# A change to a kernel

A Trainium2 kernel in Tile. Each change is traced through the code before it is run; then its result is given, and at the end why.

## The inputs

From the reference program:

~~~python
D_MODEL = 1024
BATCH = 1
SEQ = 256
DEPTH = 1
CHUNK = 64
Q_BLOCK = 128
MLA_HEADS = 8
Q_LORA = 384
KV_LORA = 256
NOPE_DIM = 64
ROPE_DIM = 32
V_DIM = 64
ROPE_THETA = 10000.0
POOL_WIDTH = 512
POOL_WINDOWS = (2, 4, 8, 16)
N_POOL_GROUPS = len(POOL_WINDOWS)
POOL_GROUP_DIM = POOL_WIDTH // N_POOL_GROUPS
MEM_LEN = 256
MEM_HEADS = 4
MEM_HEAD_DIM = D_MODEL // MEM_HEADS
N_GROUPS = 4
EXPERTS_PER_GROUP = 8
N_EXPERTS = N_GROUPS * EXPERTS_PER_GROUP
EXPERT_FF = 256
TOP_K = 2
EPS = 1e-6
IN_SPLITS = tuple(int(v) for v in np.cumsum([Q_LORA, KV_LORA, ROPE_DIM, POOL_WIDTH, D_MODEL]))
IN_COLS = Q_LORA + KV_LORA + ROPE_DIM + POOL_WIDTH + 2 * D_MODEL
DEPTH_2 = 2
GRID_W = 64
HEAD_DIM = 64
A_Q_HEADS = 8
A_KV_HEADS = 2
A_GROUP = A_Q_HEADS // A_KV_HEADS
B_HEADS = 4
B_V_DIM = 2 * HEAD_DIM
A_WIDTH = A_Q_HEADS * HEAD_DIM
B_WIDTH = B_HEADS * B_V_DIM
A_Q_COLS = A_Q_HEADS * HEAD_DIM
A_KV_COLS = A_KV_HEADS * HEAD_DIM
B_QK_COLS = 2 * B_HEADS * HEAD_DIM
N_BRANCH = 2
def setup_inputs(seed=0):
    out = dict(first_inputs(seed))
    for name, value in second_inputs(seed + 1).items():
        if name != "x":
            out[name + "_2"] = value
    return out
def setup_inputs(seed=0):
    import zlib
    import numpy as np
    out = dict(_drawn_inputs(seed))
    spreads = {}
    factors = {'mix_norm_g': 4.214,
     'q_norm_g': 8.0,
     'kv_norm_g': 7.362,
     'xattn_norm_g': 8.0,
     'mem_norm_g': 7.152,
     'b_router_group': 8.0,
     'b_router_expert': 4.045,
     'final_norm_g': 3.037,
     'ada_b_2': 4.83,
     'norm_g_2': 7.346,
     'qk_g_2': 8.0,
     'lam_p_2': 3.19,
     'subln_g_2': 38.707,
     'b_gate_2': 51.074,
     'final_g_2': 8.304}
    for name, (base, spread) in spreads.items():
        noise = np.random.default_rng([zlib.crc32(name.encode()), seed]).standard_normal(out[name].shape)
        drawn = base * np.exp(spread * noise) if base else spread * noise
        out[name] = __import__('jax').numpy.asarray(drawn.astype(out[name].dtype))
    for name, factor in factors.items():
        out[name] = (out[name] * factor).astype(out[name].dtype)
    return out
~~~

## The kernel

This version passes the check below. Parts that the changes do not touch are left out, as marked.

~~~python
import math
from contextlib import ExitStack
import numpy as np
import concourse.bass as bass
import concourse.tile as tile
from concourse import mybir
from concourse.bass import ds
F32 = mybir.dt.float32
F32R = mybir.dt.float32r
I32 = mybir.dt.int32
AF = mybir.ActivationFunctionType
ALU = mybir.AluOpType
AX = mybir.AxisListType
PSUM = bass.MemoryType.PSUM
P = 128
D = 1024
S = 256
NT = 2
KD = D // P
# ... lines 20 to 25 left out
CAP = 32
# ... lines 27 to 39 left out
def _constants():
# ... lines 41 to 45 left out
    iota = np.broadcast_to(np.arange(CAP, dtype=np.float32), (P, CAP))
    down = np.broadcast_to(np.arange(8, 0, -1, dtype=np.float32), (P, 8))
    blk = np.zeros((P, NGRP, 32), np.float32)
    for j in range(NGRP):
        blk[p, j, EPG * j + p // CAP] = 1.0
    c["moe"] = np.concatenate([tri, iota, blk.reshape(P, -1), down], axis=1)
# ... lines 52 to 72 left out
    row = np.repeat(np.arange(rows), 64) - rows // 2
    col = np.tile(np.arange(64), rows) - 32
    ang = np.stack([row, col], axis=1).astype(np.float32)[:, :, None] * inv[None, None, :]
# ... lines 76 to 98 left out
_ROWS = [
# ... lines 100 to 104 left out
    ("final_norm_g", 1024, lambda i: i["final_norm_g"]),
    ("ffn_norm_g", 1024, lambda i: i["ffn_norm_g"]),
    ("final_g", 1024, lambda i: i["final_g_2"]),
    ("b_router", 36, lambda i: np.concatenate([i["b_router_group"].reshape(-1), i["b_router_expert"].reshape(-1)])),
# ... lines 109 to 128 left out
class Stream:
# ... lines 130 to 134 left out
        self.live = {"raw": 0, "hi": 0, "lo": 0}
# ... lines 136 to 142 left out
        p.raw = K.wpool.tile([P, PIECE], F32, name="w", tag=tag, bufs=self.cap[tag])
# ... lines 144 to 148 left out
        p.hi = K.wpool.tile([P, PIECE], F32R, name="whi", tag="hi", bufs=N_HI)
# ... lines 150 to 153 left out
        p.lo = K.wpool.tile([P, PIECE], F32R, name="wlo", tag="lo", bufs=N_HI)
        K.nc.vector.tensor_sub(p.lo[:, : p.n], p.raw[:, : p.n], p.hi[:, : p.n].bitcast(F32))
        self.live[p.tag] -= 1
        p.raw = None
# ... lines 158 to 160 left out
        order, live, cap = self.order, self.live, self.cap
# ... lines 162 to 214 left out
            self.pos += 1
        p = self.order[self.pos]
        assert p.key == key, (p.key, key)
        self.pump(self.pos)
        self._run_deferred()
        assert (p.raw if p.kind == "R" else p.lo) is not None
        self.pos += 1
        return p
    def done(self, *ps):
        for p in ps:
            if p.kind == "S":
                self.live["hi"] -= 1
                self.live["lo"] -= 1
            else:
                self.live[p.tag] -= 1
            p.raw = p.hi = p.lo = None
        self.pump()
    def _ada(self, p):
        _, l, m, i = p.key
        self.K.ada_piece(l, m, i, p.raw)
        self.live[p.tag] -= 1
        p.raw = None
        if i == KD - 1:
            self.deferred.append((self.clock + 2, (l, m), lambda: self.K.ada_finish(l, m)))
    def ada_need(self, l, m):
        if (l, m) not in self.ada_done:
            if self.rec:
                self.order.append(Piece(("need", l, m), "N", 0, None))
                for i in range(KD):
                    p = Piece(("ada", l, m, i), "A", PIECE, None)
                    self._load(p, "raw")
                    self._ada(p)
            else:
                at = next((i for i, p in enumerate(self.order) if p.key == ("ada", l, m, KD - 1)))
                if self.i_lo <= at:
                    self.pump(at)
            self._run_deferred((l, m))
        return self.ada_done[(l, m)]
def _ada_src(l, m, i):
    return lambda inp: inp["ada_w_2"][l][i * P:(i + 1) * P, m * D:(m + 1) * D]
def plan(order):
    seq = [p for p in order if p.kind != "N"]
    need = {}
    n = 0
    for p in order:
        if p.kind == "N":
            need[p.key[1:]] = n
        else:
            n += 1
    first = next(i for i, p in enumerate(seq) if p.key[0] == "ffn")
    moe = next(i for i, p in enumerate(seq) if p.kind == "R")
    vecs = sorted(need)
    at = []
    early = vecs[:ADA_EARLY]
    k = 0
    tot = KD * len(early)
    for l, m in early:
        for i in range(KD):
            at.append((8 + (moe - 16 - 8) * (k + 1) / tot, (l, m, i)))
            k += 1
    late = vecs[ADA_EARLY:]
    end = need[vecs[-1]] - 24
    tot = KD * len(late)
    k = 0
    for l, m in late:
        for i in range(KD):
            at.append((first + 12 + (end - first - 12) * (k + 1) / tot, (l, m, i)))
            k += 1
    cap = len(seq)
    for i in reversed(range(len(at))):
        l, m, q = at[i][1]
        cap = min(cap, need[(l, m)] - 8 - (KD - 1 - q), at[i][0])
        at[i] = (cap, at[i][1])
    out = []
    j = 0
    for i, p in enumerate(seq):
        while j < len(at) and at[j][0] <= i:
            l, m, q = at[j][1]
            out.append(Piece(("ada", l, m, q), "A", PIECE, _ada_src(l, m, q)))
            j += 1
        out.append(Piece(p.key, p.kind, p.n, p.src))
    assert j == len(at)
    return out
ADA_EARLY = 6
class Kernel:
    def __init__(self, ctx, tc, aps, order, stop=None):
        self.tc, self.nc, self.a, self.stop = tc, tc.nc, aps, stop
        self.ctx = ctx
        e = ctx.enter_context
        self.cpool = e(tc.tile_pool(name="cpool", bufs=1))
        self.wpool = e(tc.tile_pool(name="wpool", bufs=1))
        self.psum = e(tc.tile_pool(name="psum", bufs=1, space=PSUM))
        self._tags = {}
        self.S = Stream(self, order)
        self.noff = 0
        self.order_off = {}
        self._filler, self._filled = [], 0
        self._later = []
    def piece_ap(self, p):
        if self.S.rec:
            return self.a["w"][0: P * p.n].rearrange("(p n) -> p n", p=P)
        if p.kind == "R":
            return self.a["wm"][p.off][:, : p.n]
        return self.a["w"][p.off: p.off + P * p.n].rearrange("(p n) -> p n", p=P)
    def ct(self, shape, dt=F32, name="c", tag=None, bufs=1):
        return self.cpool.tile(shape, dt, name=name, tag=tag or name, bufs=bufs)
    def ps(self, tag, name="ps"):
        bufs = {"acc": 4, "mm": 2, "tr": 2}[tag]
        return self.psum.tile([P, 512], F32, name=name, tag=tag, bufs=bufs)
    def row(self, dst, name, off=0, n=None):
        n = ROW_W[name] if n is None else n
        r = self.a["rows"]
        self.nc.scalar.dma_start(dst, bass.AP(tensor=r.tensor, offset=r.offset + ROW_OFF[name] + off,
                                              ap=[[0, P], [1, n]]))
    def gcol(self, name, i=0, n=1):
        o = COL_OFF[name] + i
        return self.cols[:, o: o + n]
    def mm3(self, out, xh, xl, wh, wl, start, stop):
        mm = self.nc.tensor.matmul
        mm(out, lhsT=xh, rhs=wh, start=start, stop=False)
        mm(out, lhsT=xh, rhs=wl, start=False, stop=False)
        mm(out, lhsT=xl, rhs=wh, start=False, stop=stop)
    def tr(self, out, in_):
        k = in_.shape[0]
        self.nc.tensor.transpose(out, in_, self.ident[:k, :k])
    def rsqrt(self, y, v, t, scale, n=1):
        V = self.nc.vector
        b2 = -((scale / 2) ** (1 / 3))
        b1 = (-b2 / 2) ** (1 / 3)
        b0 = -((b1 / 2) ** (1 / 3))
        magic = 1.5 * 2 ** 23 * (127 - 0.0450466) + 2 ** 23 * math.log2(-b0) - 2 ** 31
        V.tensor_scalar(y.bitcast(I32), v.bitcast(I32), -0.5, float(np.float32(magic)), op0=ALU.mult, op1=ALU.add)
        for b in (b0, b1, b2):
            if n == 1:
                V.scalar_tensor_tensor(t, y, v, y, op0=ALU.mult, op1=ALU.mult)
            else:
                V.tensor_tensor(t, y, y, op=ALU.mult)
                V.tensor_tensor(t, t, v, op=ALU.mult)
            V.scalar_tensor_tensor(y, t, -3.0 * b * b, y, op0=ALU.add, op1=ALU.mult)
    def small(self, n=1, name="sm"):
        return self.cpool.tile([P, 16], F32, name=name, tag="small", bufs=24)[:, :n]
    def ss(self, dst, src, scale=1.0):
        junk = self.ct([P, 512], mybir.dt.bfloat16, name="junk")
        self.nc.scalar.activation(junk[:, : src.shape[1]], src, AF.Square, scale=scale, accum_out=dst)
    def stat(self):
        return self.cpool.tile([P, 16], F32, name="stat", tag="small", bufs=24)
    def rstd(self, st, width, two=True):
        V = self.nc.vector
        if two:
            V.tensor_scalar(st[:, 2:3], st[:, 0:1], st[:, 1:2], EPS * width, op0=ALU.add, op1=ALU.add)
        else:
            V.tensor_scalar(st[:, 2:3], st[:, 0:1], EPS * width, None, op0=ALU.add)
        self.rsqrt(st[:, 3:4], st[:, 2:3], st[:, 4:5], math.sqrt(width))
        return st[:, 3:4]
    def split_T(self, hi, lo, src, gain=None):
        A, V = self.nc.scalar, self.nc.vector
        if gain is None:
            A.activation(hi, src, AF.Copy)
            V.tensor_sub(lo, src, hi.bitcast(F32))
        else:
            A.activation(hi, src, AF.Identity, scale=gain)
            V.scalar_tensor_tensor(lo, src, gain, hi.bitcast(F32), op0=ALU.mult, op1=ALU.subtract)
    def transpose_split(self, hi, lo, src, kts, t, k0=0):
        for b in range(0, kts, 4):
            n = min(4, kts - b)
            o = self.ps("tr")
            for k in range(n):
# ... lines 382 to 400 left out
    def dense(self, name, hi, lo, kt, width, src, evac, cb=512, tag="acc", outer=None, mid=None, pre=None, post=None):
# ... lines 402 to 456 left out
    def ada_piece(self, l, m, i, raw):
        V = self.nc.vector
        if i == 0:
            self.ada_acc = self.ct([P, D], name="adaacc", bufs=2)
# ... lines 461 to 467 left out
    def ada_finish(self, l, m):
        nc = self.nc
        acc = self.ada_accs.pop((l, m))
        if m % 3 == 2:
            r = self.ct([P, D], name="growt", tag="grow", bufs=3)
            self.row(r, "ada_b", (l * 9 + m) * D, D)
            for h in range(2):
                o = self.ps("tr")
                nc.tensor.matmul(o, lhsT=self.ones, rhs=acc[:, h * 512:(h + 1) * 512], start=True, stop=True)
                nc.vector.tensor_add(r[:, h * 512:(h + 1) * 512], r[:, h * 512:(h + 1) * 512], o)
        else:
            r = self.ct([P, KD], name="acolt", tag="acol", bufs=6)
            o = self.ps("tr")
            for k in range(KD):
                nc.tensor.matmul(o[:, k: k + 1], lhsT=acc[:, k * P:(k + 1) * P], rhs=self.ones[:, 0:1],
                                 start=True, stop=True)
            nc.vector.tensor_add(r, o[:, :KD], self.gcol("ada_b", (l * 9 + m) * 8, 8))
# ... lines 485 to 489 left out
        return self.cpool.tile([P, D], dt, name=name, tag="xs", bufs=2)
    def gain_row(self, name):
        r = self.ct([P, D], name="growt", tag="grow", bufs=3)
        self.row(r, name)
        return r
    def build(self):
        nc = self.nc
        a = self.a
        A = nc.scalar
        self.h = [self.ct([P, D], name=f"h{t}") for t in range(NT)]
        self.cst = self.ct([P, 256], name="cst")
        self.ident, self.ones = self.cst[:, 0:128], self.cst[:, 128:256]
        self.cols = self.ct([P, NCOL], name="cols")
        self.xh = self.ct([P, KD, S], F32R, name="xh")
        self.xl = self.ct([P, KD, S], F32R, name="xl")
        self.ada_accs = {}
        self.c_act = self.ct([P, 8], name="c_act")
        nc.sync.dma_start(self.h[0], a["x"][0:P, :])
        n1 = NormGain(self, "mix_norm_g")
# ... lines 509 to 520 left out
        for f in (self.mixer, self.cross, self.moe, self.block2):
# ... lines 522 to 530 left out
    def mixer(self, nrm):
        nc, a = self.nc, self.a
        A, V, T = nc.scalar, nc.vector, nc.tensor
        nxt = None
        with self.phase("mix1") as pool:
# ... lines 536 to 541 left out
            self.row(kvrow, "kv_norm_g")
            self.row(qrow, "q_norm_g")
            pos = self.ct([P, 2], I32, name="pos")
            invf = self.ct([P, 16], name="invf")
            A.dma_start(pos, a["pos"])
            A.dma_start(invf, a["invf"])
            cs = self.ct([P, 2, 2, 16], name="cs")
            rs = nrm.rs
            def tables():
                posf = self.small(2)
                V.tensor_copy(posf, pos)
                ang = self.ct([P, 2, 16], name="ang")
                for t in range(NT):
                    V.tensor_scalar(ang[:, t], invf, posf[:, t: t + 1], None, op0=ALU.mult)
                kk = self.ct([P, 2, 16], name="kk")
# ... lines 557 to 594 left out
            self.run(self.dense("w_kv", self.xh, self.xl, 8, 288, lambda i: w_in(i)[:, 384:672], kvz_ev, cb=288,
                                mid=lambda: nrm.post(1)))
# ... lines 597 to 619 left out
            for t in range(NT):
                kr = kvz[:, t, 256:288].unsqueeze(1)
                o = self.ct([P, 2, 1, 16], name="ro", bufs=2)
# ... lines 623 to 682 left out
                        o = self.ps("tr")
# ... lines 684 to 714 left out
                    o = self.ps("tr")
# ... lines 716 to 725 left out
                ov = self.ps("tr")
# ... lines 727 to 753 left out
            yT = lambda t: self.transpose_split(self.xh, self.xl, ga[t], KD, t)
            self.run(self.dense("w_ab", OT[0], OT[1], 4, 1024, lambda i: i["w_attn_branch"][0], ab_ev, outer=2, post=yT))
            nxt = NormGain(self, "xattn_norm_g")
            self.run(self.dense("w_mo", self.xh, self.xl, 8, 1024, lambda i: i["w_mix_out"][0], self.res_ev(0.5),
                                mid=lambda: yT(1), pre=nxt.pre, post=nxt.post))
            self.flush()
        return nxt
# ... lines 761 to 765 left out
    def cross(self, nrm):
        nc, a = self.nc, self.a
        A, V, T = nc.scalar, nc.vector, nc.tensor
        with self.phase("cross") as pool:
# ... lines 770 to 772 left out
                return pool.tile(shape, F32, name=name, tag="pt", bufs=5)
            mem = s8([P, 2, D], name="mem")
            for t in range(NT):
                A.dma_start(mem[:, t], a["mem"][t * P:(t + 1) * P, :])
            mrow = self.gain_row("mem_norm_g")
            mT = [s8([P, KD, S], F32R, name="mT") for _ in range(2)]
            mrs = [None, None]
            rs = nrm.rs
            mkT = s8([P, KD, S], name="mkT")
            mv = s8([P, 2, D], name="mv")
            def mem_T(t):
                st = self.stat()
                for b in range(2):
                    self.ss(st[:, b:b + 1], mem[:, t, b * 512:(b + 1) * 512])
                V.tensor_tensor(mem[:, t], mem[:, t], mrow, op=ALU.mult)
                mrs[t] = self.rstd(st, D)
                self.defer(1, lambda: self.transpose_split(mT[0], mT[1], mem[:, t], KD, t))
            def to_T(dst, src, t, b):
                o = self.ps("tr")
                for k in range(4):
                    self.tr(o[:, k * P:(k + 1) * P], src[:, k * P:(k + 1) * P])
                V.tensor_copy(dst[:, 4 * b:4 * b + 4, t * P:(t + 1) * P], o.rearrange("p (k c) -> p k c", k=4))
            def T_ev(dst, r, blk):
                def f(t, b, o):
                    k = pt([P, 512], "zT")
                    A.activation(k, o, AF.Identity, scale=r[t])
                    self.defer(2, lambda: to_T(dst, k, t, blk))
                return f
            def v_ev(blk):
                def f(t, b, o):
                    A.activation(mv[:, t, blk * 512:(blk + 1) * 512], o, AF.Identity, scale=mrs[t])
                return f
            qT = s8([P, KD, S], name="qT")
            def proj(b):
                sl = slice(b * 512, (b + 1) * 512)
                sv = slice(D + b * 512, D + (b + 1) * 512)
                return [
                    self.dense(f"w_xq{b}", self.xh, self.xl, 8, 512, lambda i: i["w_xq"][0][:, sl], T_ev(qT, rs, b),
                               mid=(lambda: nrm.post(1)) if b == 0 else None),
                    self.dense(f"w_xk{b}", mT[0], mT[1], 8, 512, lambda i: i["w_xkv"][0][:, sl], T_ev(mkT, mrs, b)),
                    self.dense(f"w_xv{b}", mT[0], mT[1], 8, 512, lambda i: i["w_xkv"][0][:, sv], v_ev(b)),
                ]
            p0 = proj(0)
            self.defer(2, lambda: mem_T(0))
            self.defer(3, lambda: mem_T(1))
            for g in p0:
                self.run(g)
            self._filler = proj(1)
            SC = 1.0 / math.sqrt(256.0)
            OO = s8([P, 2, 4, S], name="OO")
            def scores(hp, t):
                sc = self.ps("mm")
                for u in range(2):
                    for k in range(2):
                        c = 4 * hp + 2 * u + k
                        T.matmul(sc[:, u * S:(u + 1) * S], lhsT=qT[:, c, t * P:(t + 1) * P], rhs=mkT[:, c, :],
                                 start=(k == 0), stop=(k == 1))
                mx = self.small(4, "mx")
                V.tensor_reduce(mx[:, 0:2], sc.rearrange("p (u c) -> p u c", u=2), axis=AX.X, op=ALU.max)
                V.tensor_scalar(mx[:, 0:2], mx[:, 0:2], -SC, None, op0=ALU.mult)
                p = pt([P, 2, S], "p")
                for u in range(2):
                    A.activation(p[:, u], sc[:, u * S:(u + 1) * S], AF.Exp, bias=mx[:, u:u + 1], scale=SC,
                                 accum_out=mx[:, 2 + u:3 + u])
                rc = self.small(2, "rc")
                V.reciprocal(rc, mx[:, 2:4])
                return p, rc
            def values(hp, t, p, rc):
                o = self.ps("tr")
                for u in range(2):
                    for k in range(2):
                        self.tr(o[:, (2 * u + k) * P:(2 * u + k + 1) * P], p[:, u, k * P:(k + 1) * P])
                pT = pt([P, 2, 2, P], "pT")
                V.tensor_copy(pT, o.rearrange("p (u k c) -> p u k c", u=2, k=2))
                self.fill(1)
                ov = self.ps("tr")
                for u in range(2):
                    hd = 2 * hp + u
                    for k in range(2):
                        T.matmul(ov[:, u * S:(u + 1) * S], lhsT=pT[:, u, k], rhs=mv[:, k, hd * S:(hd + 1) * S],
# ... lines 853 to 858 stand in the diff
                self.fill(2)
                values(0, t, *p)
                self.fill(1)
            self.fill_all()
            self.flush()
            wo = {}
            def xo_get(q, b):
                wo[q, b] = self.S.get(("w_xo", q, b), "S", PIECE,
                                      lambda i: _kp(i["w_xo"][0][q * 256:(q + 1) * 256, b * 512:(b + 1) * 512]))
            def part(t, b, kh, o):
                for q in (2 * kh, 2 * kh + 1):
                    if t == 0:
                        xo_get(q, b)
                    p = wo[q, b]
                    for k in range(2):
                        kt = 2 * q + k
                        sk = (slice(None), kt, slice(t * P, (t + 1) * P))
                        sl = slice(k * 512, (k + 1) * 512)
                        self.mm3(o, self.xh[sk], self.xl[sk], p.hi[:, sl], p.lo[:, sl], kt == 0, kt == KD - 1)
                    if t == 1:
                        self.S.done(p)
            def oT(hp, t):
                o = self.ps("tr")
                src = OO[:, t].rearrange("p h c -> p (h c)")
                for k in range(4):
# ... lines 884 to 890 stand in the diff
            for b in range(2):
                part(0, b, 0, acc[b])
            values(1, 0, *p)
            p = scores(1, 1)
            oT(1, 0)
            oT(0, 1)
            for b in range(2):
                part(0, b, 1, acc[b])
                self.res_ev(1.0)(0, b, acc[b])
                nxt.pre(0, b)
            values(1, 1, *p)
            oT(1, 1)
        def tail():
            for b in range(2):
                o = self.ps("acc", "xo")
                for kh in range(2):
                    part(1, b, kh, o)
                    yield
                self.res_ev(1.0)(1, b, o)
                nxt.pre(1, b)
        nxt.tail = tail()
        return nxt
    def moe(self, nrm):
        nc, a, S_ = self.nc, self.a, self.S
        A, V, T = nc.scalar, nc.vector, nc.tensor
        E = 32
        with ExitStack() as es:
            pool = es.enter_context(self.phase("moe"))
            def one(shape, dt=F32, name="m", bufs=1):
# ... lines 920 to 935 stand in the diff
            xnT = x8([P, KD, S], name="xnT")
            xn, rs = nrm.xs, nrm.rs
            G = x8([P, 2, E, CAP], F32R, name="G")
            cw = one([P, 2, E + 1], name="cw")
            cwo = one([P, 2, E], name="cwo")
            msk = one([P, 2, E], F32R, name="msk")
            rts = [one([P, 128], name="rt", bufs=2) for _ in range(NT)]
            def route(t):
                lgo = self.ps("mm")
                for b in range(2):
                    o = self.ps("tr")
                    for k in range(4):
                        kt = 4 * b + k
                        self.tr(o[:, k * P:(k + 1) * P], xn[t][:, kt * P:(kt + 1) * P])
                    A.activation(xnT[:, 4 * b:4 * b + 4, t * P:(t + 1) * P], o.rearrange("p (k c) -> p k c", k=4), AF.Copy)
                for k in range(KD):
                    T.matmul(lgo[:, :36], lhsT=xnT[:, k, t * P:(t + 1) * P], rhs=wr[:, k], start=(k == 0), stop=(k == KD - 1))
                w = rts[t]
                lg, sel, ex = w[:, 0:36], w[:, 36:44], w[:, 44:76].rearrange("p (g e) -> p g e", g=4)
                ohg, key, oh1, oh2, sl2 = w[:, 76:80], w[:, 80:88], w[:, 88:96], w[:, 96:104], w[:, 104:112]
                sc = w[:, 112:128]
                V.scalar_tensor_tensor(lg, lgo[:, :36], rs[t], br, op0=ALU.mult, op1=ALU.add)
                def first_max(oh, x, n, m):
                    V.tensor_reduce(m, x, axis=AX.X, op=ALU.max)
                    V.scalar_tensor_tensor(key[:, :n], x, m, down[:, :n], op0=ALU.is_equal, op1=ALU.mult)
                    V.tensor_reduce(sc[:, 15:16], key[:, :n], axis=AX.X, op=ALU.max)
                    V.tensor_scalar(oh, key[:, :n], sc[:, 15:16], None, op0=ALU.is_equal)
                first_max(ohg, lg[:, 0:4], 4, sc[:, 0:1])
                V.tensor_scalar(sc[:, 1:2], sc[:, 0:1], -1.0, None, op0=ALU.mult)
                A.activation(sc[:, 4:8], lg[:, 0:4], AF.Exp, bias=sc[:, 1:2], accum_out=sc[:, 2:3])
                V.tensor_tensor(ex, lg[:, 4:36].rearrange("p (g e) -> p g e", g=4),
                                ohg.unsqueeze(2).to_broadcast([P, 4, 8]), op=ALU.mult)
                V.tensor_reduce(sel, ex.rearrange("p g e -> p e g"), axis=AX.X, op=ALU.add)
                first_max(oh1, sel, 8, sc[:, 8:9])
                V.scalar_tensor_tensor(sl2, oh1, -3.0e38, sel, op0=ALU.mult, op1=ALU.add)
                first_max(oh2, sl2, 8, sc[:, 9:10])
                gb = ohg.unsqueeze(2).to_broadcast([P, 4, 8])
                V.tensor_add(sel, oh1, oh2)
                V.tensor_tensor(msk[:, t].rearrange("p (g e) -> p g e", g=4), gb,
                                sel.unsqueeze(1).to_broadcast([P, 4, 8]), op=ALU.mult)
                V.tensor_tensor(sc[:, 10:11], sc[:, 9:10], sc[:, 8:9], op=ALU.subtract)
                A.activation(sc[:, 11:12], sc[:, 10:11], AF.Exp)
                V.scalar_tensor_tensor(sc[:, 12:13], sc[:, 11:12], 1.0, sc[:, 2:3], op0=ALU.add, op1=ALU.mult)
                V.reciprocal(sc[:, 13:14], sc[:, 12:13])
                V.scalar_tensor_tensor(key, oh2, sc[:, 11:12], oh1, op0=ALU.mult, op1=ALU.add)
                V.tensor_scalar(key, key, sc[:, 13:14], None, op0=ALU.mult)
                V.tensor_tensor(cw[:, t, :E].rearrange("p (g e) -> p g e", g=4), gb,
                                key.unsqueeze(1).to_broadcast([P, 4, 8]), op=ALU.mult)
                A.activation(cw[:, t, E:], rs[t], AF.Copy)
            hi = [self.xh.rearrange("p k s -> p (k s)")[:, t * D:(t + 1) * D] for t in range(NT)]
            lo = [self.xl.rearrange("p k s -> p (k s)")[:, t * D:(t + 1) * D] for t in range(NT)]
            for _ in range(MOE_R0):
                next(nrm.tail)
            with self.tc.high_priority(MOE_RP):
                route(0)
            self.run(nrm.tail)
            with self.tc.high_priority(MOE_RP):
                route(1)
            for t in range(NT):
                A.activation(hi[t], xn[t], AF.Copy)
                V.tensor_sub(lo[t], xn[t], hi[t].bitcast(F32))
            rko = self.ps("acc", "rk")
            T.matmul(rko[:, 0:32], lhsT=trr, rhs=msk[:, 0], start=True, stop=True)
            T.matmul(rko[:, 32:64], lhsT=onr, rhs=msk[:, 0], start=True, stop=False)
            T.matmul(rko[:, 32:64], lhsT=trr, rhs=msk[:, 1], start=False, stop=True)
            T.matmul(rko[:, 64:96], lhsT=onr, rhs=msk[:, 0], start=True, stop=False)
            T.matmul(rko[:, 64:96], lhsT=onr, rhs=msk[:, 1], start=False, stop=True)
            rk = one([P, 2, E], name="rk2")
            off = one([P, 2, E], name="off")
            V.tensor_scalar(off, msk.bitcast(F32), -1000.0, 1000.0, op0=ALU.mult, op1=ALU.add)
            V.tensor_tensor(rk, rko[:, 0:64].rearrange("p (t e) -> p t e", t=2), off, op=ALU.add)
            total = one([P, 1], name="total")
            V.tensor_reduce(total, rko[:, 64:96], axis=AX.X, op=ALU.max)
            Gr = G.rearrange("p t e s -> p t (e s)")
            Gf = G.bitcast(F32).rearrange("p t e s -> p t (e s)")
            xg = []
            def overflow():
                cnti = one([P, 1], I32, name="cnti")
                V.tensor_copy(cnti, total)
                V.tensor_scalar(cwo, rk, float(CAP) - 0.5, None, op0=ALU.is_ge)
                V.tensor_tensor(cwo, cwo, cw[:, :, :E], op=ALU.mult)
                self.overflow(xnT, cwo, rs, cnti, pool)
            def gather(q):
                for t in range(NT):
                    es = slice(8 * q, 8 * q + 8)
                    V.tensor_tensor(G[:, t, es], rk[:, t, es].unsqueeze(2).to_broadcast([P, 8, CAP]),
                                    iota.unsqueeze(1).to_broadcast([P, 8, CAP]), op=ALU.is_equal)
                x = x8([P, KD, 2 * P], name="xg")
                xg.append(x)
                gs = [Gr[:, t, q * 256:(q + 1) * 256] for t in range(NT)]
                for k2 in range(KD // 2):
                    o = self.ps("tr")
# ... lines 1028 to 1039 left out
            cws, rss = one([P, NGRP], name="cws"), one([P, NGRP], name="rss")
            cwt = one([P, 2, E], name="cwt")
            def slot_weights(q):
                o = self.ps("tr")
# ... lines 1044 to 1056 left out
                o = self.ps("tr")
# ... lines 1058 to 1079 left out
            for j in range(NGRP):
                gu = self.ps("mm")
                for k in range(KD):
                    for h in range(2):
                        p = S_.get(("gu", j, k, h), "R", PIECE, src(j, h, "gu", k))
                        for e in (2 * h, 2 * h + 1):
                            c = (j % 2) * P + e * CAP
                            T.matmul(gu[e * CAP:(e + 1) * CAP, :], lhsT=xg[j // 2][:, k, c:c + CAP],
                                     rhs=p.raw[:, (e % 2) * 512:(e % 2 + 1) * 512], start=(k == 0), stop=(k == KD - 1),
                                     tile_position=(0, e * CAP))
# ... lines 1090 to 1096 left out
                si = one([P, FB], name="si")
                A.activation(si, gu[:, :FB], AF.Silu, scale=rss[:, j:j + 1])
                hid = one([P, FB], name="hid")
# ... lines 1100 to 1102 left out
                o = self.ps("tr")
                for k in range(2):
                    self.tr(o[:, k * P:(k + 1) * P], hid[:, k * P:(k + 1) * P])
                hT = one([P, 2, P], name="hT")
                V.tensor_copy(hT, o[:, :256].rearrange("p (k c) -> p k c", k=2))
                ys = [self.ps("tr", "y"), self.ps("mm", "y")]
                yh, yl = self.xs_tile(F32R, "yh"), self.xs_tile(F32R, "yl")
                prev = (yh, yl)
                for b in range(2):
                    for k, h in ((0, 0), (0, 1), (1, 0), (1, 1)):
                        p = S_.get(("dn", j, k, b, h), "R", PIECE, src(j, h, "dn", k, b))
                        for e in (2 * h, 2 * h + 1):
                            T.matmul(ys[b][e * CAP:(e + 1) * CAP, :], lhsT=hT[:, k, e * CAP:(e + 1) * CAP],
                                     rhs=p.raw[:, (e % 2) * 512:(e % 2 + 1) * 512], start=(k == 0), stop=(k == 1),
                                     tile_position=(0, e * CAP))
                        S_.done(p)
                    sl = slice(b * 512, (b + 1) * 512)
                    with self.tc.high_priority(MOE_URG if j == NGRP - 1 else 0):
                        A.activation(yh[:, sl], ys[b], AF.Copy)
                        V.tensor_sub(yl[:, sl], ys[b], yh[:, sl].bitcast(F32))
                        if j == NGRP - 1:
                            combine(j, yh, yl, (b,))
                            for t in range(NT):
                                self.res_ev(1.0)(t, b, acc[t][b])
                                fin.pre(t, b)
                if j == OVF_AT:
                    overflow()
            if self.stop != "moe":
                with self.tc.high_priority(MOE_URG):
                    fin.post(0)
        return fin
    def overflow(self, xnT, cwo, rs, cnti, pool):
        nc, a = self.nc, self.a
        A, V, T = nc.scalar, nc.vector, nc.tensor
# ... lines 1137 to 1142 left out
        with self.tc.If(n > CAP):
            with self.tc.For_i(0, NGRP, 1) as j:
                for e in range(EPG):
# ... lines 1146 to 1150 left out
                    for t in range(NT):
                        for k in range(KD):
                            if k % 2 == 0:
                                load(k // 2)
                            T.matmul(gu, lhsT=xnT[:, k, t * P:(t + 1) * P], rhs=w[:, k % 2], start=(k == 0),
                                     stop=(k == KD - 1))
# ... lines 1157 to 1168 left out
    def res_gate(self, t, b, o, row, f):
        V = self.nc.vector
        tmp = self.ct([P, 512], name="rg", tag="xf", bufs=2)
        sl = slice(b * 512, (b + 1) * 512)
        V.scalar_tensor_tensor(tmp, o, f, row[:, sl], op0=ALU.mult, op1=ALU.mult)
        V.tensor_add(self.h[t][:, sl], self.h[t][:, sl], tmp)
    def block2(self, nrm):
        for l in range(DEPTH2):
            last = l == DEPTH2 - 1
            nrm = self.ffn(l, 0, nrm, lambda: NormMod(self, l, 1))
            if self.stop == f"ffn{l}0":
                return
            nrm = self.mix2(l, nrm, lambda: NormMod(self, l, 2))
            if self.stop == f"mix{l}":
                return
            nrm = self.ffn(l, 1, nrm, (lambda: NormOut(self, "final_g")) if last else (lambda: NormMod(self, l + 1, 0)))
            if self.stop == f"ffn{l}1":
                return
        return nrm
    def ffn(self, l, w, nrm, nxt):
        nc, S_ = self.nc, self.S
        A, V, T = nc.scalar, nc.vector, nc.tensor
        with self.phase(f"ffn{l}{w}") as pool:
# ... lines 1192 to 1199 left out
            def gu_part(o, t, q, p):
                for k in range(2):
                    kt = 2 * q + k
                    sl = (slice(None), kt, slice(t * P, (t + 1) * P))
                    self.mm3(o, self.xh[sl], self.xl[sl], p.hi[:, k * 512:(k + 1) * 512],
                             p.lo[:, k * 512:(k + 1) * 512], kt == 0, kt == KD - 1)
# ... lines 1206 to 1213 left out
                o = self.ps("tr")
# ... lines 1215 to 1235 left out
            for t in range(NT):
# ... lines 1237 to 1245 left out
                if t == 0:
                    nrm.post(1)
# ... lines 1248 to 1283 left out
            nx = nxt()
            row = S_.ada_need(l, 3 * i3 + 2)
            def fin(t):
                for b in range(2):
                    self.res_gate(t, b, acc[t][b], row, 0.5)
                    nx.pre(t, b)
            fin(0)
# ... lines 1291 to 1297 left out
            fin(1)
        return nx
    def mix2(self, l, nrm, nxt):
        nc, a, S_ = self.nc, self.a, self.S
        A, V, T = nc.scalar, nc.vector, nc.tensor
        lam_init = 0.8 - 0.6 * float(np.exp(-0.3 * l))
        with self.phase(f"mix2{l}") as pool:
# ... lines 1305 to 1308 left out
            def one(shape, dt=F32, name="m", bufs=1):
                return pool.tile(shape, dt, name=name, tag=name, bufs=bufs)
            cst = one([P, 128], name="cst2")
            A.dma_start(cst, a["mix2"][:, 0:128])
            cs = cst.rearrange("p (t j a b) -> p t j a b", t=2, j=2, a=2)
            dist = pt([P, 512], "dist")
            A.dma_start(dist, a["mix2"][:, 128:640])
            g2 = one([P, 128], name="g2")
            self.row(g2, "qk_g", l * 128, 128)
            lp = pt([P, 256], "lp")
            self.row(lp, "lam_p", l * 256, 256)
            distr = one([P, 2, S], F32R, name="distr")
            diag = one([P, 4, P], F32R, name="diag")
            tab = one([P, 512], name="tab").rearrange("p (t j c a u b) -> p t j c a u b", t=2, j=2, c=2, a=2, u=2)
# ... lines 1323 to 1350 left out
                o = self.ps("tr")
# ... lines 1352 to 1358 left out
            self.run(self.dense(("qkd", l), self.xh, self.xl, 8, 1024, lambda i: w_in(i)[:, 768:1792], d_ev, outer=2,
                                mid=lambda: nrm.post(1)))
            tables()
            vd = s4([P, 2, 512], name="vd")
            va = one([P, 2, 128], name="va")
            qaT = s4([P, 4, S], name="qaT")
            kaT = one([P, 2, S], name="kaT")
            st = [one([P, 4, 10], name="st10", bufs=2) for _ in range(NT)]
# ... lines 1367 to 1400 left out
            def gate_ev(dst, off):
                hold = {}
                def f(t, b, o):
                    if t == 0:
                        hold[b] = pool.tile([P, 512], F32, name="bg", tag="bg", bufs=1)
                        self.row(hold[b], "b_gate", l * 2048 + off + b * 512, 512)
# ... lines 1407 to 1426 left out
            st4 = [one([P, 4, 4], name="st4", bufs=2) for _ in range(NT)]
# ... lines 1428 to 1439 left out
                o = self.ps("tr")
# ... lines 1441 to 1469 left out
                ov = self.ps("tr")
# ... lines 1471 to 1485 left out
                o = self.ps("tr")
# ... lines 1487 to 1509 left out
                ov = self.ps("tr")
# ... lines 1511 to 1549 left out
            yT = lambda t: self.transpose_split(self.xh, self.xl, ga[t], KD, t)
            self.run(self.dense(("ba", l), yaT[0], yaT[1], 4, 1024, lambda i: i["w_ba_2"][l], a_ev, outer=2, post=yT))
            row = S_.ada_need(l, 5)
            nx = nxt()
            def o_ev(t, b, o):
                self.res_gate(t, b, o, row, 0.5)
# ... lines 1556 to 1564 left out
class NormGain:
    def __init__(self, K, name):
        self.K = K
        self.g = K.gain_row(name)
        self.xs, self.st, self.rs = [None] * NT, [None] * NT, [None] * NT
    @urgent
    def pre(self, t, b):
        K = self.K
        if b == 0:
            self.xs[t] = K.xs_tile()
            self.st[t] = K.stat()
        sl = slice(b * 512, (b + 1) * 512)
        K.nc.vector.tensor_tensor(self.xs[t][:, sl], K.h[t][:, sl], self.g[:, sl], op=ALU.mult)
        K.ss(self.st[t][:, b:b + 1], K.h[t][:, sl])
        if b == 1:
            self.rs[t] = K.rstd(self.st[t], D)
    @urgent
    def post(self, t):
        K = self.K
        K.transpose_split(K.xh, K.xl, self.xs[t], KD, t)
        self.xs[t] = None
# ... lines 1586 to 1606 left out
class NormMod:
# ... lines 1608 to 1624 left out
    def post(self, t):
        K = self.K
        A, V = K.nc.scalar, K.nc.vector
# ... lines 1628 to 1630 left out
        for b in range(2):
            o = K.ps("tr")
# ... lines 1633 to 1635 left out
            xf = K.ct([P, 4, P], name="xf", tag="xf", bufs=2)
# ... lines 1637 to 1647 left out
class NormFinal(NormMod):
    def __init__(self, K, name, l, i):
        super().__init__(K, l, i)
        self.g = K.gain_row(name)
    @urgent
    def pre(self, t, b):
        K = self.K
        V = K.nc.vector
        if b == 0:
            self.st[t] = K.stat()
        st = self.st[t]
        hs = K.h[t][:, b * 512:(b + 1) * 512]
        K.ss(st[:, b:b + 1], hs)
        V.tensor_tensor(hs, hs, self.g[:, b * 512:(b + 1) * 512], op=ALU.mult)
        K.ss(st[:, 5 + b:6 + b], hs)
        if b == 1:
            r = K.rstd(st, D)
            V.tensor_scalar(st[:, 5:6], st[:, 5:6], st[:, 6:7], r, op0=ALU.add, op1=ALU.mult)
            V.tensor_scalar(st[:, 7:8], st[:, 5:6], r, EPS * D, op0=ALU.mult, op1=ALU.add)
            K.rsqrt(st[:, 8:9], st[:, 7:8], st[:, 9:10], math.sqrt(D))
            V.tensor_tensor(st[:, 10:11], st[:, 8:9], r, op=ALU.mult)
            self.scaled(t, st[:, 10:11])
            K.nc.scalar.activation(K.h[t][:, :512], K.h[t][:, :512], AF.Copy, scale=r)
            V.tensor_scalar(K.h[t][:, 512:], K.h[t][:, 512:], r, None, op0=ALU.mult)
_FIXED = [
    ("x", (S, D)), ("mem", (S, D)), ("cols", (P, NCOL)), ("rows", (NROW,)), ("pool_w", (4, P, P)), ("w_router", (D, 36)),
# ... lines 1674 to 1722 left out
~~~

## The check

Each version is built for the chip and then run in the instruction-level simulator with its race detector on. The run must end, and the outputs must be finite and agree with the reference within bounds. A version can fail by a data race, a semaphore race, a deadlock, NaN or inf, wrong values, a read of memory that it has not written, or a refusal by the build. The simulator fills memory that was never written with NaN and refuses most reads of bytes that still belong to an earlier tile. Tile gives a tile its slot at its first write; tiles of one tag take their slots in the order in which the code first writes them, while other ready work may be reordered; a deadlock over slots is found when the kernel is built.

## Change 1, to the kernel above

~~~diff
--- before.py
+++ after.py
@@ -853,6 +853,14 @@
                                  start=(k == 0), stop=(k == 1))
                 V.tensor_tensor(OO[:, t, 2 * hp:2 * hp + 2], ov.rearrange("p (u c) -> p u c", u=2),
                                 rc.unsqueeze(2).to_broadcast([P, 2, S]), op=ALU.mult)
+            nxt = NormGain(self, "ffn_norm_g")
+            n = 128 + CAP + 256 + 8
+            m = self.ct([P, n + KD * 36 + 36], name="mcst")
+            nxt.cst, nxt.wr, nxt.br = m[:, :n], m[:, n:n + KD * 36].rearrange("p (k n) -> p k n", k=KD), m[:, n + KD * 36:n + KD * 36 + 36]
+            A.dma_start(nxt.cst, a["moe"])
+            A.dma_start(nxt.wr, a["w_router"].rearrange("(k p) n -> p k n", p=P))
+            self.row(nxt.br, "b_router")
+            nxt.fin = NormFinal(self, "final_norm_g", 0, 0)
             self.fill(2)
             for t in range(NT):
                 p = scores(0, t)
@@ -884,7 +892,6 @@
                     self.tr(o[:, k * P:(k + 1) * P], src[:, (4 * hp + k) * P:(4 * hp + k + 1) * P])
                 sl = (slice(None), slice(4 * hp, 4 * hp + 4), slice(t * P, (t + 1) * P))
                 self.split_T(self.xh[sl], self.xl[sl], o.rearrange("p (k c) -> p k c", k=4))
-            nxt = NormGain(self, "ffn_norm_g")
             p = scores(1, 0)
             oT(0, 0)
             acc = [self.ps("acc", "xo") for _ in range(2)]
@@ -920,16 +927,10 @@
                 return pool.tile(shape, dt, name=name, tag=name, bufs=bufs)
             def x8(shape, dt=F32, name="x8"):
                 return pool.tile(shape, dt, name=name, tag="x8", bufs=5)
-            fin = NormFinal(self, "final_norm_g", 0, 0)
-            cst = one([P, 128 + CAP + 256 + 8], name="mcst")
-            A.dma_start(cst, a["moe"])
+            fin, cst, wr, br = nrm.fin, nrm.cst, nrm.wr, nrm.br
             tri, iota = cst[:, 0:128], cst[:, 128:128 + CAP]
             down = cst[:, 128 + CAP + 256:]
             blk = cst[:, 128 + CAP:128 + CAP + 256].rearrange("p (j e) -> p j e", j=NGRP)
-            wr = one([P, KD, 36], name="wr")
-            A.dma_start(wr, a["w_router"].rearrange("(k p) n -> p k n", p=P))
-            br = one([P, 36], name="br")
-            self.row(br, "b_router")
             trr, onr = one([P, P], F32R, name="trr"), one([P, P], F32R, name="onr")
             A.activation(trr, tri, AF.Copy)
             A.activation(onr, self.ones, AF.Copy)
~~~

### Trace

1. The diff, hunk by hunk.
   - Hunk 1, in `cross` before `self.fill(2)`: adds `NormGain(self, "ffn_norm_g")` (a `[P, 1024]` row, tag `grow`, bufs 3), a `cpool` tile `mcst`, two ACT-queue DMAs and one row DMA into its slices, and `NormFinal(self, "final_norm_g", 0, 0)` (a second `grow` tile, plus `NormMod.__init__`).
   - Hunk 2: removes the later `nxt = NormGain(...)`, which stood after `self.fill_all()` and `self.flush()`.
   - Hunk 3, in `moe`: removes `fin`, `cst`, `wr`, `br` and their DMAs; takes them from `nrm`.

2. `mcst`: n = 128 + 32 + 256 + 8 = 424, and KD*36 = 288, and 36 for the bias, so 748 fp32 columns. The slices are [0:424], [424:712], [712:748]. `c["moe"]` is tri 128, iota 32, blk 8*32 = 256, down 8: 424 columns. The `wr` view is `[P, 8, 36]`, matching the rearranged source. Are all columns written before `route` reads `wr`, `br`, `down`? The three DMAs cover 748 of 748 under the same tile, and Tile orders the readers after them. Closed.

3. Space: 2992 bytes per partition move from the `moe` phase pool to `cpool`, so they also count in the other phases. The other sizes are largely left out and no total can be formed; this remains a small build risk.

4. Names: `nxt` is a local of `cross`; `scores`, `values`, `to_T` do not use it, and `nxt.pre(0, b)` and `tail` come later. `moe(nrm)` receives that object, so `nrm.fin` and the rest exist. `wr[:, k]` has shape `[P, 36]` as before. Closed.

5. `NormFinal(..., 0, 0)` now runs earlier. Its base constructor's body is left out. If it asks for ada vectors (0,0) and (0,1), are they available? `plan` recomputes `need` and caps each at `need - 8 - (KD-1-q)`, and `ada_need` pumps if needed. These are the first two of six early vectors, placed in the first third of the interval. Closed as far as printed.

6. Tag `grow` needs a lifetime list. It has 3 slots, written by `gain_row` and by `ada_finish` when `m % 3 == 2`. The ada rows in the early group (`ADA_EARLY = 6`, sorted: (0,0) to (0,5)) are (0,2) and (0,5). Row (0,2) is fetched by `S_.ada_need(l, 3 * i3 + 2)` in the first `ffn`, row (0,5) by `S_.ada_need(l, 5)` in `mix2`. Both outlive `moe`.

7. Placement: the last early piece has k + 1 = tot = 48, so its position is 8 + (moe - 24) = moe - 16. The last pieces before `moe` are `w_xo` (4 q by 2 b = 8) and `proj(1)`: three denses of 8*512 columns. With PIECE 1024, as `_kp` of a 256 by 512 block fills one piece, each is 4 pieces, 12 in all. So `proj(1)` spans moe - 20 to moe - 9, and the last (0,5) piece stands just before the `w_xk1` pieces, inside the filler. Its finish is deferred further by `self.clock + 2`. Row (0,2) ends near half of the range, well before.

8. Program order of `grow` before the change: mix_norm_g gain, then xattn gain, mem row, (0,2) around them, (0,5) during the fills, then ffn gain after `fill_all` and `flush`, then final gain in `moe`. Live with the ffn gain: (0,2), (0,5), ffn = 3. The final gain waits for the ffn gain's last reader, `nxt.pre(1, 1)` in the tail; the tail needs nothing of the final gain. That drains.

9. Order after the change: (0,2), then the ffn gain, then the final gain, then `self.fill(2)`, and (0,5) during the fills. The mem row dies after `mem_T(1)`, the xattn gain in the mixer. Three slots are then held by (0,2) until the first `ffn`, ffn gain until the tail, final gain until `fin.pre(1, 1)` at the end of `moe`. Row (0,5) is the fourth; its first write, the `ada_b` row DMA, must wait for the ffn gain's release.

10. Does anything needed for that release stand behind row (0,5)? In `ada_finish`, for h = 0 and 1, `o = self.ps("tr")` receives the `ones` matmul, and `tensor_add(r, r, o)` is `o`'s only reader. The add needs `r` loaded, which needs the slot. Tag `tr` has bufs 2, so these two tiles take both slots and keep them.

11. Next `tr` users in code order: `values` transposes into `self.ps("tr")`, later `oT` does too. First writes of one tag keep code order, so these cannot overtake. The tail's `part(1, b, kh, o)` reads `self.xh` and `self.xl` written by `oT(·, 1)`, which needs `tr`. Thus: row (0,5) waits for the ffn gain's release, that waits for the tail's `pre(1, 1)`, that for `oT`, that for a `tr` slot, that for the add into row (0,5). This is a closed cycle. Reordering ready work does not open it, since none of these is ready.

12. Could (0,5) finish before the new lines? The pump's look-ahead (lines 160 to 214, and N_HI) is left out. At the new point the last piece taken is moe - 21. Even if the pump consumes the ada piece at moe - 16 early, the two-clock deferral puts the finish in the fills unless the look-ahead is long. In that other case the final gain would simply wait as in step 8. The cycle is the likelier reading.

13. Other places: the moved ACT-queue DMAs have no dependency on the tail, and `fin.post(0)` and `fin.pre` use the same object. No race, since Tile places the semaphores. No value changes, as the gains and constants are the same.

14. Forecast: the fault met first is the slot cycle through `grow` and `tr`, found when the kernel is built. Behind it stand the unsummed space growth, and a pass if the look-ahead were long enough to finish (0,5) ahead of the new lines.

Verdict before the run: it deadlocks (chance of passing: 20 in 100).

### Result

The version deadlocked.

~~~text
DeadlockException: Deadlock detected!
Tile growt_2333 (needed by I-2334, InstDMACopy from kernel.py::327) is waiting for a slot of tag 'grow' of pool 'cpool' (bufs=3); all of that tag's slots are held by growt_1420, growt_2141, growt_2147.
Tile ps_2393 (needed by I-2394, InstMatmult from kernel.py::339) is waiting for a slot of tag 'tr' of pool 'psum' (bufs=2); all of that tag's slots are held by ps_2335, ps_2338.
Tile w_2695 (needed by I-2696, InstDMACopy from kernel.py::144) is waiting for a slot of tag 'hi' of pool 'wpool' (bufs=8); all of that tag's slots are held by whi_2445, whi_2463, whi_2505, whi_2517, whi_2529, whi_2541, whi_2593, whi_2605.
Tile w_2697 (needed by I-2698, InstDMACopy from kernel.py::144) is waiting for a slot of tag 'lo' of pool 'wpool' (bufs=8); all of that tag's slots are held by wlo_2503, wlo_2515, wlo_2527, wlo_2539, wlo_2591, wlo_2603, wlo_2621, wlo_2631.
Tile w_2956 (needed by I-2957, InstDMACopy from kernel.py::144) is waiting for a slot of tag 'raw' of pool 'wpool' (bufs=4); all of that tag's slots are held by w_2595, w_2607, w_2623, w_2633.
If the tiles on a line above must be live at the same time, raise bufs= for their tag or give some of them another tag.
  line 1721, in kernel: nc, order, consts = _build(plan(order))
  line 1697, in _build: with tile.TileContext(nc) as tc, ExitStack() as ctx:
~~~

## Trying a fix

Steps 9 to 11 found it: growt_2333 is row (0,5), shut out of `grow` (bufs=3) by growt_2141, growt_2147 and growt_1420, likely row (0,2); ps_2335 and ps_2338 are its `tr` pair. The early `nxt.fin` line took the third slot, so the final gain must be created later.

~~~diff
--- before.py
+++ after.py
@@ -861,5 +861,4 @@
             A.dma_start(nxt.wr, a["w_router"].rearrange("(k p) n -> p k n", p=P))
             self.row(nxt.br, "b_router")
-            nxt.fin = NormFinal(self, "final_norm_g", 0, 0)
             self.fill(2)
             for t in range(NT):
@@ -928,5 +927,6 @@
             def x8(shape, dt=F32, name="x8"):
                 return pool.tile(shape, dt, name=name, tag="x8", bufs=5)
-            fin, cst, wr, br = nrm.fin, nrm.cst, nrm.wr, nrm.br
+            fin = NormFinal(self, "final_norm_g", 0, 0)
+            cst, wr, br = nrm.cst, nrm.wr, nrm.br
             tri, iota = cst[:, 0:128], cst[:, 128:128 + CAP]
             down = cst[:, 128 + CAP + 256:]
~~~

Row (0,2), the ffn gain and row (0,5) now fill the three `grow` slots. The final gain comes fourth, in `moe`, and waits for the tail's `nxt.pre(1, 1)`, which needs nothing from it, as in the passing kernel. The ffn gain and the router constants stay early. The remaining risk is `mcst`: 2992 bytes per partition in `cpool` during every phase, against totals that are largely left out. Chance of passing: 86 in 100.

The patched version passed the check.

The run confirms that creating `NormFinal` in `moe` cures the slot cycle and that `mcst` fits in `cpool`; the patched version was not run on a chip. The message does not name the rows: the two `tr` tiles numbered right after growt_2333 point to a row of `ada_finish`, and that this row is (0,5) follows from the placement in step 7. The patch gives up the early load of the final gain, while the ffn gain and the router constants stay early. "so the final gain must be created later" is too strong: the message itself offers a larger `bufs=` or another tag, neither of which was tried.

## Why change 1 failed

The rule is the check's own: Tile gives a tile its slot at its first write, in code order within a tag. A slot comes free only after its holder's last use. Before the change the code wrote row (0,5) ahead of the ffn gain and the final gain. Only the final gain had to wait, and nothing that the ffn gain's release needed stood behind it.

On a chip. The build stops while the instructions are being ordered, so no program exists and nothing reaches a chip.

The trace in hindsight. The forecast was right, and steps 9 to 11 decided it. Step 7 rests on the left-out body of `dense`, step 5 on the left-out constructor, step 12 on the unseen look-ahead; the deadlock settles that (0,5) was not finished ahead of the new lines. Step 11 leaves `to_T` out of the later `tr` users, although the deferred work of `proj(1)` runs it too; the cycle through `oT` is the same with it. The doubt in step 3, the space growth, is settled by the patched version, which keeps the same `mcst` tile in `cpool` and passes.

To carry over. When a change moves a long-lived tile's first write earlier, list every tile of its tag that is live or first written in the widened interval, background work included, and count them against `bufs`. For each tile that must then wait, see whether the release it waits for needs anything that stands behind it, such as a slot of another tag that its work holds while it waits.
